# A change to a kernel

A Trainium2 kernel in raw Bass. Each change is traced through the code before it is run; then its result is given, and at the end why.

## The inputs

From the reference program:

~~~python
D_MODEL = 1024
BATCH = 1
SEQ = 256
DEPTH = 2
DEC_BATCH = 8
DEC_SEQ = 8
PAST_LEN = 1024
PAGE_SIZE = 128
N_META = 16
EPS = 1e-6
POOL_WINDOWS = (2, 4, 8, 16)
N_POOL_GROUPS = len(POOL_WINDOWS)
POOL_GROUP = D_MODEL // N_POOL_GROUPS
POOL_BUF = max(POOL_WINDOWS) - 1
N_HEADS = 16
Q_LORA = 384
KV_LORA = 256
QK_NOPE = 64
QK_ROPE = 32
V_HEAD = 64
ROPE_BASE = 10000.0
Q_BLOCK = 128
ATTN_SCALE = (QK_NOPE + QK_ROPE) ** -0.5
D_FF = 2816
N_EXPERTS = 8
TOP_K = 2
N_POOL_LAYERS = (DEPTH + 1) // 2
N_ATTN_LAYERS = DEPTH // 2
kernel_name = 'hybrid_pool_mla_moe_step'
~~~

The reference program's inputs, by name, type and shape:

~~~text
x_prompt: float32 [1, 256, 1024]
x_sample: float32 [8, 8, 1024]
cache_ckv: float32 [1, 81, 128, 256]
cache_kpe: float32 [1, 81, 128, 32]
state_pool: float32 [1, 8, 15, 1024]
page_table: int32 [8, 8]
meta_tokens: float32 [16, 1024]
g_mix: float32 [2, 1024]
g_ffn: float32 [2, 1024]
g_final: float32 [1024]
pool_w: float32 [1, 4, 256, 256]
pool_scale: float32 [1, 1024]
mla_w_in: float32 [1, 1024, 672]
mla_g_q: float32 [1, 384]
mla_g_kv: float32 [1, 256]
mla_w_uq: float32 [1, 384, 1536]
mla_w_uk: float32 [1, 256, 16, 64]
mla_w_uv: float32 [1, 256, 16, 64]
mla_w_o: float32 [1, 1024, 1024]
ffn_w_gate: float32 [1, 1024, 2816]
ffn_w_up: float32 [1, 1024, 2816]
ffn_w_down: float32 [1, 2816, 1024]
moe_w_router: float32 [1, 1024, 8]
moe_b_router: float32 [1, 8]
moe_w_gate: float32 [1, 8, 1024, 2816]
moe_w_up: float32 [1, 8, 1024, 2816]
moe_w_down: float32 [1, 8, 2816, 1024]
~~~

## The kernel

This version passes the check below. Parts that the changes do not touch are left out, as marked.

~~~python
from contextlib import ExitStack
import numpy as np
import concourse.bass as bass
from concourse import mybir
F32 = mybir.dt.float32
F32R = mybir.dt.float32r
BF16 = mybir.dt.bfloat16
I32 = mybir.dt.int32
ALU = mybir.AluOpType
ACT = mybir.ActivationFunctionType
AX = mybir.AxisListType
P = 128
D = 1024
KD = D // P
# ... lines 15 to 72 left out
def landed(i, last=False):
    order = LAST if last else ITER
    slot = (NF + i) % RING
    every = sum(transfers(u) for k, u in enumerate(ITER) if (NF + k) % RING == slot)
    here = sum(transfers(u) for k, u in enumerate(order[:i + 1]) if (NF + k) % RING == slot)
# ... lines 78 to 95 left out
POOL_ORDER = [(0, 0), (1, 0), (0, 1), (1, 1), (2, 0), (2, 1)]
def shape_constants():
# ... lines 98 to 126 left out
    for g, w in enumerate(WINDOWS):
# ... lines 128 to 142 left out
def program(nc, a, o):
# ... lines 144 to 158 left out
    SCR = place("SCR", [P, D], F32)
# ... lines 160 to 240 left out
    QLL = [place(f"QLL{c}", [P, NB, H * NS], F32R, off) for c, off in enumerate((SCR_OFF, S7 + 4 * NPG * KC))]
# ... lines 242 to 251 left out
    CC = [place(f"CC{i}", [P, NPG, KC], F32, off) for i, off in enumerate((S1, S1 + 4 * NPG * KC, S7))]
# ... lines 253 to 257 left out
    CTR = [place(f"CTR{i}", [3 * ROPE, PAST], F32R, off) for i, off in enumerate((S2 + 32768, S5 + 32768))]
# ... lines 259 to 315 left out
    PS = ctx.enter_context(nc.psum_tensor("PS", [P, 8, 512], F32))
# ... lines 317 to 331 left out
    win_in, wuq_in, wukv_in, wo_in = (sem(n) for n in ("win_in", "wuq_in", "wukv_in", "wo_in"))
    cache_in = [sem(f"cache_in{i}") for i in range(3)]
    knew_in = sem("knew_in")
    squares, normed = sem("squares"), sem("normed")
# ... lines 336 to 341 left out
    x_pooled, x_dense, x_mixed, x_added = (sem(n) for n in ("x_pooled", "x_dense", "x_mixed", "x_added"))
# ... lines 343 to 372 left out
    do_mm, do_ev, wo_mm = sem("do_mm"), sem("do_ev"), sem("wo_mm")
# ... lines 374 to 380 left out
    def load_dense(sp, c, slot):
# ... lines 382 to 384 left out
        for g, w in enumerate(("ffn_w_gate", "ffn_w_up")):
# ... lines 386 to 411 left out
    def scaled_half(half):
        weights = PW[:, 4 * half:4 * half + 4, :].rearrange("p (g c) n -> p g c n", c=2)
        scale = PSC[:, half * 512:half * 512 + 512].rearrange("p (g n) -> p g n", g=2)
        return weights, scale.unsqueeze(2).to_broadcast([P, 2, 2, 256])
    @block.sync
    def _(sp):
# ... lines 418 to 421 left out
        for t, (lo, hi) in enumerate(POOL_PARTS):
# ... lines 423 to 439 left out
        sp.wait_ge(x_pooled, NT)
# ... lines 441 to 470 left out
        sp.dma_start(WO[:, :, :], a["mla_w_o"][0].rearrange("(k p) n -> p k n", p=P)).then_inc(wo_in, 16)
# ... lines 472 to 508 left out
    def _(pool):
# ... lines 510 to 526 left out
        for t, (lo, hi) in enumerate(POOL_PARTS):
# ... lines 528 to 562 left out
        for i, t in enumerate(MIXED):
            pool.wait_ge(squares, 3 * NT + i + 1)
            inverse_roots(9 + t, 1, 1, inverse_root)
            if i:
                for k in ((0, 1) if i == 1 else (2,)):
                    t = MIXED[k]
# ... lines 569 to 590 left out
            nc.gpsimd.tensor_copy(GC[:, :], GT[:, bass.ds(j, 1)]).then_inc(gate_picked, 1)
            pool.wait_ge(y_stored, 16 * j + TOKENS_STORED)
            pool.wait_ge(i_y, rows_made)
            nc.gpsimd.tensor_copy(IDXY[:, :], IDS[:, bass.ds(j, 1)]).then_inc(i_iy, 2)
            pool.wait_ge(i_idx, 1)
            pool.wait_ge(i_iy, rows_made)
            pool.indirect_dma_start(XD, bass.IndirectOffsetOnAxis(IDXY[:, 0:1], 0), YS[:, :], None, compute_op=ALU.add)\
                .then_inc(y_stored, 16)
        nc.gpsimd.tensor_copy(GC[:, :], GT[:, bass.ds(before_last, 1)]).then_inc(gate_picked, 1)
        roots_of(4)
        pool.wait_ge(stored, count[0])
        pool.wait_ge(pool_out, 16 * 2)
    @block.scalar
    def _(act):
        link = linker(act, act_step)
        def split_high(dst, src, n, loaded, count):
            act.wait_ge(loaded, count)
            if not (isinstance(n, int) and n < HIGH):
                act.wait_ge(unit_used, n - HIGH + 1)
            nc.scalar.copy(dst, src).then_inc(unit_high, 1)
        def square(n, t, ready, count, before=None, junk=SCR):
            act.wait_ge(ready, count)
            before = t if before is None else before
            if before:
                act.wait_ge(squares, NT * n + before)
            nc.scalar.activation(junk[0:TT, :], X[:, t, :], ACT.Square, scale=1 / 32,
                                 accum_out=SS[:, 3 * n + t:3 * n + t + 1]).then_inc(squares, 1)
        def tile_high(n, t):
            for g in range(2):
                act.wait_ge(turned[n], 2 * t + g + 1)
                nc.scalar.copy(HTH[:, 4 * g:4 * g + 4, t * TT:(t + 1) * TT],
                               PS[:, g, 0:4 * TT].rearrange("p (d t) -> p d t", d=4)).then_inc(turned_act[n], 1)
        def tokens_split(t):
            act.wait_ge(normed, t + 1)
            nc.scalar.copy(HNH[:, t, :], HN[:, t, :]).then_inc(pool_high, 1)
        def pooled(d):
            act.wait_ge(pool_mm, d + 1)
            nc.scalar.copy(DTH[:, d, :], PS[:, d, 0:T]).then_inc(pool_act, 1)
        def pool_weights(c):
            act.wait_ge(pool_table, 4) if c else act.wait_ge(pool_w_scaled, 1)
            nc.scalar.copy(PWH[:, 4 * c:4 * c + 4, :], PW[:, 4 * c:4 * c + 4, :]).then_inc(pool_w_high, 1)
        for h in range(2):
            act.wait_ge(row_spread, h + 1)
            nc.scalar.copy(G[0][:, h * 512:(h + 1) * 512], PS[0:TT, h, :]).then_inc(spread_out, 1)
        square(0, 0, x_in[0], 16 * 3)
        tokens_split(0)
        square(0, 1, x_in[1], 16)
        square(0, 2, x_in[2], 16)
        tokens_split(1)
        tokens_split(2)
        act.wait_ge(pool_in, 16)
        nc.scalar.copy(STH[:, :], ST[:, :]).then_inc(pool_high, 1)
        for d in range(0, KD, 4):
            for i in range(4):
                pooled(d + i)
            pool_weights(d // 4)
        def first_high(u):
            split_high(dense_high(u), dense_raw(0, u), u, dn_in[0] if u == 2 else gu_in[0], 16 if u == 2 else 32)
# ... lines 649 to 656 stand in the diff
        first_high(2)
        def dense_step(c, q, fills, last):
            nxt = (c + 1) % RING_D
            for j in range(2):
                tile = 2 * q + j
                act.wait_ge(gate_mm, tile + 1)
                nc.scalar.activation(SG[:, :], PS[:, 0, 0:T], ACT.Silu).then_inc(silu_done, 1)
                act.wait_ge(act_made, tile + 1)
                nc.scalar.copy(AH[:, j, :], AF[:, :]).then_inc(act_high, 1)
                if last and j == 0:
                    act.wait_ge(win_in, 16)
                    for k in range(KD):
                        nc.scalar.copy(WINH[k][:, :], WIN[:, k, :]).then_inc(wide_high, 1)
                if not last:
                    split_high(dense_high(j), dense_raw(nxt, j), 3 * (q + 1) + j, gu_in[nxt], fills * 32)
            if not last:
                split_high(dense_high(2), dense_raw(nxt, 2), 3 * (q + 1) + 2, dn_in[nxt], fills * 16)
        with act.Fori(0, NC // RING_D) as r:
            for i in range(RING_D):
                dense_step(i, r * RING_D + i, r + 1 + (i + 1) // RING_D, False)
        for c in range(NC // RING_D * RING_D, NC):
            dense_step(c % RING_D, c, (c + 1) // RING_D + 1, c == NC - 1)
        def tile_out(i):
            act.wait_ge(turned[3], 2 * i + 1)
            nc.scalar.copy(HT3[:, i % 2, 0:4, :], PS[:, 0, 0:4 * TT].rearrange("p (d t) -> p d t", d=4))\
              .then_inc(turned_act[3], 1)
        def projected(t):
            act.wait_ge(proj_mm, 2 * t + 1)
            link(nc.scalar.copy(PR[:, t, 0:PROJ // 2], PS[0:TT, 2 + 2 * t, 0:PROJ // 2]))
            act.wait_ge(proj_mm, 2 * t + 2)
            nc.scalar.copy(PR[:, t, PROJ // 2:PROJ], PS[0:TT, 3 + 2 * t, 0:PROJ // 2]).then_inc(proj_out, 1)
            act.wait_ge(proj_out, t + 1)
            act.wait_ge(sq_q, 2 * t) if t else act.wait_ge(squares, 2 * NT + NT)
            nc.scalar.activation(SCR[0:TT, 0:QL], PR[:, t, 0:QL], ACT.Square, scale=float(QL) ** -0.5,
                                 accum_out=SS[:, 15 + t:16 + t]).then_inc(sq_q, 1)
            act.wait_ge(sq_q, 2 * t + 1)
            nc.scalar.activation(SCR[0:TT, 0:KL], PR[:, t, QL:QL + KL], ACT.Square, scale=1 / 16,
                                 accum_out=SS[:, 18 + t:19 + t]).then_inc(sq_q, 1)
        def latent_high(t):
            act.wait_ge(lat_t, 2 * t + 1)
            nc.scalar.copy(CQTH[:, :, t * TT:(t + 1) * TT], PS[:, 0, 0:3 * TT].rearrange("p (n t) -> p n t", n=3))\
              .then_inc(lat_h, 1)
        square(2, 0, x_dense, 1)
        square(2, 1, x_dense, 2)
        tile_high(2, 0)
        square(2, 2, x_dense, 3)
        tile_high(2, 1)
        projected(0)
        act.wait_ge(wuq_in, 16)
        def query_weights_high(k):
            nc.scalar.copy(WUQH[:, k, :], WUQ[:, k, :]).then_inc(wide_high, 1)
        query_weights_high(0)
        tile_high(2, 2)
        query_weights_high(1)
        projected(1)
        query_weights_high(2)
        latent_high(0)
        projected(2)
# ... lines 715 to 747 left out
        def rotary_copy(i):
            act.wait_ge(operand_high, 1)
            nc.scalar.copy(QPS[i * ROPE:(i + 1) * ROPE, :, :], QPS[2 * ROPE:3 * ROPE, :, :].bitcast(F32)).then_inc(operand_high, 1)
        act.wait_ge(qt_dve, H // 2)
        act.wait_ge(qt_act, H // 2)
        nc.scalar.copy(QPS[2 * ROPE:3 * ROPE, :, :].rearrange("p b (h s) -> p h b s", h=H),
                       QTR[NOPE:QH, :, 0:SMP].rearrange("p h (b s) -> p h b s", b=NB)).then_inc(operand_high, 1)
        query_latents_high(0)
        rotary_copy(0)
        query_latents_high(1)
        rotary_copy(1)
        query_latents_high(2)
        act.wait_ge(lat_e, 9)
        nc.scalar.copy(NKH[:, :, :], CKT[:, :, 0:SMP]).then_inc(operand_high, 1)
        query_latents_high(3)
        act.wait_ge(pool_step, 1)
        nc.scalar.activation(SS[:, 24:26], NHALF[:, :], ACT.Exp)
        for i in (0, 2):
            nc.scalar.copy(NKR[i * ROPE:(i + 1) * ROPE, :], KPT[NOPE:QH, 0:SMP]).then_inc(operand_high, 1)
        for g in range(6):
            cache_out(0, g)
        for u in range(NAU + 2):
            if u < NAU:
                act.wait_ge(s_nm, u + 1)
                probs, st = PP[u % 4], RPS[u % 4]
                parts = ((0, P), (P, 3 * P)) if AU[u][0] == "head" else ((0, TP),)
                for i, (lo, hi) in enumerate(parts):
                    nc.scalar.activation(probs[:, lo:hi], probs[:, lo:hi], ACT.Exp, scale=SCALE, bias=st[:, 2 + i:3 + i],
                                         accum_out=st[:, 4 + i:5 + i]).then_inc(s_exp, 2 // len(parts))
            if u >= 2:
                w = u - 2
                act.wait_ge(s_pt, w + 1)
                if AU[w][0] == "head":
                    nc.scalar.copy(PPT[w % 2][:, :], PS[:, 3 + w % 2, 0:384]).then_inc(s_ptc, 2)
                else:
                    nc.scalar.copy(PPT[w % 2][:, 0:256], PS[:, 3 + w % 2, 0:256]).then_inc(s_ptc, 1)
                    nc.scalar.copy(PPT[w % 2][0:16, 256:384], PS[0:16, 3 + w % 2, 256:384]).then_inc(s_ptc, 1)
        for b in range(NB):
            if b + 1 < NB:
                for g in range(3):
                    cache_out(b + 1, g)
            act.wait_ge(d_nm, b + 1)
            nc.scalar.activation(PD[:, 0:PAST], PS[:, 0:2, :].rearrange("p b n -> p (b n)"), ACT.Exp, scale=SCALE,
                                 bias=DS[:, 3:4], accum_out=DS[:, 4:5]).then_inc(d_exp, 1)
            nc.scalar.activation(PD[:, PAST:PAST + NS], DM[:, :], ACT.Exp, scale=SCALE,
                                 bias=DS[:, 3:4], accum_out=DS[:, 5:6]).then_inc(d_exp, 1)
            if b + 1 < NB:
                cache_out(b + 1, 3)
            act.wait_ge(d_pt, 3 * b + 1)
            nc.scalar.copy(PDT[:, 0:4, :].rearrange("p a q -> p (a q)"), PS[:, turn_bank("probs", b, 0), :]).then_inc(d_ptc_act, 1)
            if b + 1 < NB:
                cache_out(b + 1, 4)
                cache_out(b + 1, 5)
            if b:
                latent_out(b - 1)
            if b >= NB - 2:
                square(3, MIXED[b - NB + 2], x_mixed, 2 * (b - NB + 2) + 2, b - NB + 2, JUNK)
        latent_out(NB - 1)
# ... lines 806 to 814 stand in the diff
        def split(j, i, last=False):
            every, here = landed(i, last) if i < NU else landed(i - NU)
            slot = (NF + i) % RING
            split_high(UH[(NF + i) % HIGH][:, :], RAW[slot][:, :], NU * (j + 1) + NF + i, raw_in[slot],
                       16 * (every * (j + i // NU) + here))
        split_first(0)
        split_first(1)
        def tokens_high(m):
            for g in range(2):
                act.wait_ge(i_xt, 2 * m + g + 1)
                nc.scalar.copy(XH[:, 4 * g:4 * g + 4, :].rearrange("p k c -> p (k c)"), PS[:, 6 + g, :]).then_inc(i_xh, 1)
        def gate(c, used):
            act.wait_ge(unit_used, used)
            width = CHUNKS[c][1]
            nc.scalar.activation(EG[:, 0:width], PS[:, 0:2, :].rearrange("p b n -> p (b n)")[:, 0:width], ACT.Silu).then_inc(i_sg, 1)
        def hidden_high(c, j):
            for g in range(2):
                n = 4 if c < 2 or g == 0 else 2
                act.wait_ge(i_t, 6 * j + 2 * c + g + 1)
                nc.scalar.copy(ATH[:, 4 * g:4 * g + n, :].rearrange("p k c -> p (k c)"), PS[:, 6 + g, 0:n * P]).then_inc(i_ath, 1)
        split_first(2)
        act.wait_ge(r_dve, 1)
        nc.scalar.activation(RC[:, 6:8, :], RC[:, 4:6, :], ACT.Exp).then_inc(r_act, 1)
        nc.scalar.activation(YS[:, 0:2], RPS[0][:, 0:2], ACT.Silu).then_inc(i_y, 2)
        tokens_high(0)
        for n in range(NF):
            if n == NF - 2:
                gate(0, NU + NF - 1)
            split_first(n + HIGH) if n + HIGH < NF else split(0, n + HIGH - NF)
        def item(j, last):
            order = LAST if last else ITER
            for i in range(len(order)):
                if last and i == DN0:
                    act.wait_ge(y_stored, 16 * j + TOKENS_STORED)
                if i + HIGH < len(order):
                    split(j, i + HIGH, last)
                elif not last:
                    split(j, i + HIGH)
                if i == 0:
                    hidden_high(0, j)
                elif i == DN0 - 2:
                    gate(1, NU * (j + 1) + NF + DN0 - 1)
                elif i == GU2 - 1:
                    hidden_high(1, j)
                elif i == DN1 - 2:
                    gate(2, NU * (j + 1) + NF + DN1 - 1)
                elif i == DN1 - 1 and not last:
                    tokens_high(j + 1)
                elif i == (GU0 - 2 if last else GU0 - 1):
                    hidden_high(2, j)
                elif i == DN2 - 2 and not last:
                    gate(0, NU * (j + 1) + NF + DN2 - 1)
            act.wait_ge(gate_picked, j + 1)
            if not last:
                act.wait_ge(y_stored, 16 * j + TOKENS_STORED)
            for h in range(2):
                if h == 0 or last:
                    act.wait_ge(back_half, h + 1) if last else act.wait_ge(unit_used, NU * (j + 1) + NF + len(order))
# ... lines 873 to 879 left out
        for t in range(NT):
            square(4, t, x_added, t + 1)
    @block.vector
    def _(dve):
        link = linker(dve, dve_step)
        V_ = nc.vector
        link(V_.memset(ONES[:, :], 1.0))
        link(V_.memset(ZB[:, :], 0.0))
        def norm(n, gain, tiles=range(NT)):
            for t in tiles:
                i = 3 * n + t
                dve.wait_ge(inverse_root, NT * n + t + 1)
                V_.scalar_tensor_tensor(out=HN[:, t, :], in0=X[:, t, :], scalar=RS[:, i:i + 1], in1=gain,
                                        op0=ALU.mult, op1=ALU.mult).then_inc(normed, 1)
        def tile_out(i):
            dve.wait_ge(turned[3], 2 * i + 2)
            V_.tensor_copy(HT3[:, i % 2, 4:8, :], PS[:, 1, 0:4 * TT].rearrange("p (d t) -> p d t", d=4))\
              .then_inc(turned_dve[3], 1)
        def split_low(dst, src, high, n):
            dve.wait_ge(unit_high, n + 1)
            V_.tensor_tensor(dst, src, high.bitcast(F32), ALU.subtract).then_inc(unit_low, 1)
        def tile_low(n, t):
            for g in range(2):
                dve.wait_ge(turned_act[n], 2 * t + g + 1)
                where = (slice(None), slice(4 * g, 4 * g + 4), slice(t * TT, (t + 1) * TT))
                V_.tensor_tensor(HTL[where], PS[:, g, 0:4 * TT].rearrange("p (d t) -> p d t", d=4),
                                 HTH[where].bitcast(F32), ALU.subtract).then_inc(turned_dve[n], 1)
        dve.wait_ge(spread_out, 2)
        def tokens_split(t):
            dve.wait_ge(pool_high, t + 1)
            V_.tensor_tensor(HNL[:, t, :], HN[:, t, :], HNH[:, t, :].bitcast(F32), ALU.subtract).then_inc(pool_low, 1)
        def pooled(d):
            dve.wait_ge(pool_act, d + 1)
            V_.tensor_tensor(DTL[:, d, :], PS[:, d, 0:T], DTH[:, d, :].bitcast(F32), ALU.subtract).then_inc(pool_dve, 1)
        def pool_weights(c):
            dve.wait_ge(pool_w_high, c + 1)
            part = (slice(None), slice(4 * c, 4 * c + 4), slice(None))
            V_.tensor_tensor(PWL[part], PW[part], PWH[part].bitcast(F32), ALU.subtract).then_inc(pool_dve, 1)
        for t in range(NT):
            norm(0, G[0][:, :], (t,))
            tokens_split(t)
        dve.wait_ge(pool_high, NT + 1)
        V_.tensor_tensor(STL[:, :], ST[:, :], STH[:, :].bitcast(F32), ALU.subtract).then_inc(pool_low, 1)
        dve.wait_ge(pool_w_in, 16 * 2)
        weights, scale = scaled_half(0)
        V_.tensor_tensor(weights, weights, scale, ALU.mult).then_inc(pool_w_scaled, 1)
        for d in range(0, KD, 4):
            for i in range(4):
                pooled(d + i)
            pool_weights(d // 4)
        def first_low(u):
            split_low(dense_low(0, u), dense_raw(0, u), dense_high(u), u)
        def add_pooled(t, half):
            dve.wait_ge(pool_y, POOL_ORDER.index((t, half)) + 1)
            cols = slice(half * 512, half * 512 + 512)
            ins = V_.tensor_tensor(X[:, t, cols], X[:, t, cols], PS[0:TT, 2 * t + half, :], ALU.add)
            if half == 0:
                link(ins)
            else:
                ins.then_inc(x_pooled, 1)
# ... lines 940 to 952 stand in the diff
        tile_low(1, 1)
        tile_low(1, 2)
        first_low(1)
        first_low(2)
        def dense_step(c, q, last):
            nxt = (c + 1) % RING_D
            for j in range(2):
                tile = 2 * q + j
                dve.wait_ge(silu_done, tile + 1)
                dve.wait_ge(unit_used, 3 * q + j + 1)
                if j == 0:
                    dve.wait_ge(unit_low, 3 * q + 3)
                else:
                    dve.wait_ge(act_low, tile)
                V_.tensor_tensor(AF[:, :], SG[:, :], PS[:, 1, 0:T], ALU.mult).then_inc(act_made, 1)
                dve.wait_ge(act_high, tile + 1)
                V_.tensor_tensor(AL[:, j, :], AF[:, :], AH[:, j, :].bitcast(F32), ALU.subtract).then_inc(act_low, 1)
                if last and j == 0:
                    for k in range(KD):
                        dve.wait_ge(wide_high, k + 1)
                        V_.tensor_tensor(WINL[:, k, :], WIN[:, k, :], WINH[k][:, :].bitcast(F32), ALU.subtract)\
                          .then_inc(wide_low, 1)
                if not last:
                    split_low(dense_low(nxt, j), dense_raw(nxt, j), dense_high(j), 3 * (q + 1) + j)
            if not last:
                split_low(dense_low(nxt, 2), dense_raw(nxt, 2), dense_high(2), 3 * (q + 1) + 2)
        with dve.Fori(0, NC // RING_D) as r:
            for i in range(RING_D):
                dense_step(i, r * RING_D + i, False)
        for c in range(NC // RING_D * RING_D, NC):
            dense_step(c % RING_D, c, c == NC - 1)
        def dense_in(t):
            dve.wait_ge(dense_done, t + 1) if t < NT - 1 else dve.wait_ge(unit_used, NU)
            for half in range(2):
                cols = slice(half * 512, half * 512 + 512)
                ins = V_.tensor_tensor(X[:, t, cols], X[:, t, cols], PS[0:TT, 2 + 2 * t + half, :], ALU.add)
                if half == 0:
                    link(ins)
            ins.then_inc(x_dense, 1)
        dve.wait_ge(small_in, 16 * 6)
        cos = cn("cos", TT).rearrange("p (t f) -> p t f", t=NT)
        sin = cn("sin", TT).rearrange("p (t f) -> p t f", t=NT)
        def latent(t):
            dve.wait_ge(inverse_root_qk, t + 1)
            dve.wait_ge(proj_out, t + 1)
            V_.scalar_tensor_tensor(out=PR[:, t, 0:QL], in0=PR[:, t, 0:QL], scalar=RS[:, 15 + t:16 + t],
                                    in1=GQ[:, :], op0=ALU.mult, op1=ALU.mult)
            V_.scalar_tensor_tensor(out=KVN[:, t, 0:KL], in0=PR[:, t, QL:QL + KL], scalar=RS[:, 18 + t:19 + t],
                                    in1=GKV[:, :], op0=ALU.mult, op1=ALU.mult)
            x1, x2 = PR[:, t, QL + KL:QL + KL + HALF], PR[:, t, QL + KL + HALF:PROJ]
            V_.tensor_tensor(KR[:, 0, :], x1, cos[:, t, :], ALU.mult)
            V_.tensor_tensor(KR[:, 1, :], x2, sin[:, t, :], ALU.mult)
            V_.tensor_tensor(KR[:, 2, :], x2, cos[:, t, :], ALU.mult)
            link(V_.tensor_tensor(KR[:, 3, :], x1, sin[:, t, :], ALU.mult))
            link(V_.tensor_tensor(KVN[:, t, KL:KL + HALF], KR[:, 0, :], KR[:, 1, :], ALU.subtract))
            V_.tensor_tensor(KVN[:, t, KL + HALF:KV], KR[:, 2, :], KR[:, 3, :], ALU.add).then_inc(latent_ready, 1)
            dve.wait_ge(latent_ready, t + 1)
# ... lines 1010 to 1093 left out
        for u in range(NAU + 4):
            if u < NAU:
# ... lines 1096 to 1099 left out
                for i, (lo, hi, mask) in enumerate(parts):
                    ins = V_.tensor_tensor_reduce(probs[:, lo:hi], PS[:, u % 3, lo:hi], mask, 1.0, LOW, ALU.add, ALU.max,
                                                  st[:, i:i + 1])
                    link(ins)
                V_.tensor_scalar(st[:, 2:2 + len(parts)], st[:, 0:len(parts)], -SCALE, None, ALU.mult).then_inc(s_nm, 1)
            if 1 <= u <= NAU:
                w = u - 1
                probs, st = PP[w % 4], RPS[w % 4]
                parts = ((0, P), (P, 3 * P)) if AU[w][0] == "head" else ((0, TP),)
                dve.wait_ge(s_exp, 2 * w + 2)
                link(V_.reciprocal(st[:, 6:6 + len(parts)], st[:, 4:4 + len(parts)]))
                for i, (lo, hi) in enumerate(parts):
                    V_.tensor_scalar(probs[:, lo:hi], probs[:, lo:hi], st[:, 6 + i:7 + i], None, ALU.mult)\
                      .then_inc(s_norm, 2 // len(parts))
            if u == 1:
                values_out(5)
            if u - 4 in PAIR_DONE:
                p = PAIR_DONE[u - 4]
                dve.wait_ge(s_o, u - 3)
                V_.tensor_copy(OT[:, p, SMP:T], PS[:, 5 + p % 3, 0:TP]).then_inc(s_oc, 1)
        def mix_in(i):
            t, half = MIXED[i // 2], i % 2
            cols = slice(half * 512, half * 512 + 512)
            dve.wait_ge(wo_mm, i + 1)
            V_.tensor_tensor(X[:, t, cols], X[:, t, cols], PS[0:TT, mix_bank(i), :], ALU.add).then_inc(x_mixed, 1)
        def latent_output(b):
            dve.wait_ge(d_o, b + 1)
            V_.tensor_scalar(OL[:, :], PS[:, 7, 0:KL], DS[:, 7:8], None, ALU.mult).then_inc(d_ol, 1)
        for b in range(NB):
            if b:
                latent_output(b - 1)
            dve.wait_ge(d_s, b + 1)
            link(V_.tensor_tensor_reduce(DM[:, :], PS[:, 2, 0:NS], cn("maskd"), 1.0, LOW, ALU.add, ALU.max, DS[:, 0:1]))
            link(V_.tensor_reduce(DS[:, 1:2], PS[:, 0:2, :].rearrange("p b n -> p (b n)"), AX.X, ALU.max))
            link(V_.tensor_tensor(DS[:, 2:3], DS[:, 0:1], DS[:, 1:2], ALU.max))
            V_.tensor_scalar(DS[:, 3:4], DS[:, 2:3], -SCALE, None, ALU.mult).then_inc(d_nm, 1)
            if b + 1 < NB:
                for g in range(4):
                    cache_out(b + 1, g)
            dve.wait_ge(d_exp, 2 * b + 2)
            link(V_.tensor_tensor(DS[:, 6:7], DS[:, 4:5], DS[:, 5:6], ALU.add))
            link(V_.reciprocal(DS[:, 7:8], DS[:, 6:7]))
            dve.wait_ge(d_pt, 3 * b + 2)
            V_.tensor_copy(PDT[:, 4:8, :].rearrange("p a q -> p (a q)"), PS[:, turn_bank("probs", b, 1), :]).then_inc(d_ptc_dve, 1)
            dve.wait_ge(d_pt, 3 * b + 3)
            V_.tensor_copy(PDT[0:NS, 8, :], PS[0:NS, 2, P:2 * P]).then_inc(d_ptc_dve, 1)
            if b + 1 < NB:
                cache_out(b + 1, 4)
                cache_out(b + 1, 5)
            for i in range(4):
                if MIX_UNITS[8 * i + 7] == b:
                    mix_in(i)
        latent_output(NB - 1)
        def norm_mixed(i):
            t = MIXED[i]
            dve.wait_ge(inverse_root, 3 * NT + i + 1)
            V_.scalar_tensor_tensor(out=HN[:, t, :], in0=X[:, t, :], scalar=RS[:, 9 + t:10 + t], in1=G[2][:, :],
                                    op0=ALU.mult, op1=ALU.mult).then_inc(normed, 1)
        dve.wait_ge(later_gain_in, 32)
        dve.wait_ge(stored, 16 * (3 + 2 * NT))
        dve.wait_ge(d_olt, NB)
# ... lines 1161 to 1170 stand in the diff
            split_low(LOWS[n][:, :], RAW[n][:, :], UH[n % HIGH][:, :], NU + n)
        def split(j, i):
            slot = (NF + i) % RING
            split_low(LOWS[slot][:, :], RAW[slot][:, :], UH[(NF + i) % HIGH][:, :], NU * (j + 1) + NF + i)
        def rt(i):
            return RT[:, i, :, :]
        def rc(i):
            return RC[:, i, :]
        def wide(x):
            return x.unsqueeze(2).to_broadcast([TT, NT, NE])
        logits = PS[0:TT, 5, 0:NT * NE].rearrange("p (t e) -> p t e", t=NT)
        hots = RT[:, 2:4, :, :]
        ridx = cn("ridx", TT).unsqueeze(1).to_broadcast([TT, NT, NE])
        link(V_.memset(ONEH[:, :], 1.0))
        link(V_.tensor_copy(UPH[:, :], cn("upper", TT)))
        dve.wait_ge(small_in, 16 * 6)
        dve.wait_ge(r_mm, 1)
        link(V_.tensor_tensor(rt(1), logits, BR[:, :].unsqueeze(1).to_broadcast([TT, NT, NE]), ALU.add))
        def one_hot_of_max(src, dst):
            link(V_.tensor_reduce(rc(0), src, AX.X, ALU.max))
            link(V_.tensor_tensor(rt(6), src, wide(rc(0)), ALU.is_equal))
            link(V_.tensor_tensor(rt(6), rt(6), ridx, ALU.mult))
            link(V_.tensor_reduce(rc(1), rt(6), AX.X, ALU.max))
            link(V_.tensor_tensor(dst, rt(6), wide(rc(1)), ALU.is_equal))
        one_hot_of_max(rt(1), rt(2))
        link(V_.scalar_tensor_tensor(out=rt(4), in0=rt(2), scalar=LOW, in1=rt(1), op0=ALU.mult, op1=ALU.add))
        one_hot_of_max(rt(4), rt(3))
        V_.tensor_tensor(BOTH[:, :, :], rt(2), rt(3), ALU.add).then_inc(diag_made, 1)
        def pick(src, dst):
            for i in range(2):
                ins = V_.tensor_tensor(RT[:, 6 + i, :, :], src, hots[:, i, :, :], ALU.mult)
            link(ins)
            link(V_.tensor_reduce(dst, RT[:, 6:8, :, :], AX.X, ALU.add))
        dve.wait_ge(r_cnt_mm, 1)
        link(V_.tensor_tensor(FL[:, :, :], PS[:, 3, 64:64 + NE].unsqueeze(2).to_broadcast([P, NE, NT]),
                              cn("steps").rearrange("p (e m) -> p e m", e=NE), ALU.is_gt))
        link(V_.tensor_reduce(TO[:, 0, :], FL[:, :, :], AX.X, ALU.add))
        link(V_.tensor_tensor(TR[:, :, :], TO[:, 0:1, :].to_broadcast([P, NE, NE]),
                              cn("tri").rearrange("p (e f) -> p e f", e=NE), ALU.mult))
        link(V_.tensor_reduce(TO[:, 1, :], TR[:, :, :], AX.X, ALU.add))
        link(V_.tensor_tensor(TO[:, 2, :], TO[:, 1, :], TO[:, 0, :], ALU.subtract))
        link(V_.scalar_tensor_tensor(out=rt(9), in0=TO[0:TT, 2:3, :].to_broadcast([TT, NT, NE]), scalar=float(CAP),
                                     in1=PS[0:TT, 3, 0:NT * NE].rearrange("p (t e) -> p t e", t=NT), op0=ALU.mult, op1=ALU.add))
        pick(rt(9), RC[:, 8:10, :])
        pos = RC[:, 8:10, :].rearrange("p i t -> p (i t)")
        link(V_.tensor_tensor(GE[:, :, :], pos.unsqueeze(2).to_broadcast([TT, 2 * NT, MAXI + 2]),
                              cn("slots", TT).unsqueeze(1).to_broadcast([TT, 2 * NT, MAXI + 2]), ALU.is_ge))
        link(V_.tensor_reduce(SB[:, 0, :], GE[:, :, 1:MAXI + 2], AX.X, ALU.add))
        link(V_.scalar_tensor_tensor(out=SB[:, 1, :], in0=SB[:, 0, :], scalar=-float(CAP), in1=pos, op0=ALU.mult, op1=ALU.add))
        V_.tensor_tensor(OB[:, :, :], cn("iota", TT).unsqueeze(1).to_broadcast([TT, 2 * NT, P]),
                         SB[:, 1, :].unsqueeze(2).to_broadcast([TT, 2 * NT, P]), ALU.is_equal)
        link(V_.tensor_tensor(OA[:, :, :], GE[:, :, 0:MAXI + 1], GE[:, :, 1:MAXI + 2], ALU.subtract))
        for i in range(2):
            ins = V_.tensor_tensor(MV[:, i * NT:(i + 1) * NT, :], OA[:, i * NT:(i + 1) * NT, :],
                                   cn("tokens", TT).unsqueeze(2).to_broadcast([TT, NT, MAXI + 1]), ALU.mult)
        ins.then_inc(diag_made, 1)
        dve.wait_ge(r_cnt_mm, 2)
        V_.tensor_copy(IDX[:, :], PS[:, 7, 0:MAXI + 1]).then_inc(i_idx, 1)
# ... lines 1229 to 1265 left out
        for v, part in enumerate((GH[:, :, :].bitcast(F32), GF[:, :, :])):
# ... lines 1267 to 1322 left out
    def _(pe):
        mm = nc.tensor.matmul
        def turn_tile(n, t, before=None):
            before = t if before is None else before
            pe.wait_ge(normed, NT * n + before + 1)
            if before:
                pe.wait_ge(turned_act[n], before * (2 if n < 3 else 1))
                pe.wait_ge(turned_dve[n], before * (2 if n < 3 else 1))
            for d in range(KD):
                ins = nc.tensor.transpose(PS[:, d // 4, d % 4 * TT:(d % 4 + 1) * TT], HN[:, t, d * P:(d + 1) * P],
                                          ident[0:TT, 0:TT])
                if d % 4 == 3:
                    ins.then_inc(turned[n], 1)
# ... lines 1336 to 1385 left out
        for n, (t, half) in enumerate(POOL_ORDER):
# ... lines 1387 to 1391 left out
            for g in (2 * half, 2 * half + 1):
                for c in range(2):
                    d = 2 * g + c
                    ins = three(PS[0:TT, 2 * t + half, g % 2 * 256:(g % 2 + 1) * 256], DTH[:, d, cols], DTL[:, d, cols],
# ... lines 1396 to 1398 left out
        for t in range(NT):
            turn_tile(1, t)
        pe.wait_ge(x_pooled, NT)
        for bank in range(2, 8):
# ... lines 1403 to 1464 left out
        turn_tile(2, 0)
        pe.wait_ge(wide_low, KD)
        project_in(0, 0)
        turn_tile(2, 1)
        project_in(0, 1)
        project_in(1, 0)
        turn_tile(2, 2)
# ... lines 1472 to 1530 left out
        def turn_cache(b, g):
            part, half = g // 2, g % 2
# ... lines 1533 to 1537 left out
            for i in range(4):
                ins = nc.tensor.transpose(PS[0:rows, turn_bank("cache", b, g), i * P:(i + 1) * P],
                                          CC[b % 3][:, 4 * half + i, c0:c0 + rows], ident)
            ins.then_inc(d_ct, 1)
        def values(n):
            (p0, rows), half = KB[n // 2], n % 2
            if 2 <= n < 4:
                pe.wait_ge(v_ev, n - 1)
            for c in range(2):
                ins = mm(PS[0:rows, value_bank(n), :], CKT[:, c, SMP + p0:SMP + p0 + rows],
                         WUV[:, c, half * 512:(half + 1) * 512], start=(c == 0), stop=(c == 1))
# ... lines 1549 to 1579 left out
        def prompt_values(u):
# ... lines 1581 to 1589 left out
            else:
                for i in range(GROUP):
# ... lines 1592 to 1595 left out
                    for kb, (_, kr) in enumerate(KB):
# ... lines 1597 to 1611 left out
        def project_out(i, k):
            t, half = MIXED[i // 2], i % 2
            if k == 0 and 1 <= i < 4:
                pe.wait_ge(x_mixed, i)
            ins = mm(PS[0:TT, mix_bank(i), :], OT[:, k, t * TT:(t + 1) * TT], WO[:, k, half * 512:(half + 1) * 512],
                     start=(k == 0), stop=(k == KD - 1))
            if k == KD - 1:
                ins.then_inc(wo_mm, 1)
        mixed = [0]
        def fill(b, count):
            for _ in range(count):
                assert MIX_UNITS[mixed[0]] == b
                project_out(mixed[0] // KD, mixed[0] % KD)
# ... lines 1625 to 1630 left out
            ins.then_inc(d_olt, 1)
        for b in range(NB):
            pe.wait_ge(d_cte_dve, 6 * b + 6)
            if b == 0:
                pe.wait_ge(ql_ev, 7)
            for n in range(3):
                width = 512 if n < 2 else NS
                if n == 2 and b >= 2:
                    pe.wait_ge(d_olc, b - 1)
                here = slice(n * 512, n * 512 + 512) if n < 2 else slice(b * NS, (b + 1) * NS)
                high, low, rotary = (CTH[b % 2], CTL[b % 2], CTR[b % 2]) if n < 2 else (NKH, NKL, NKR)
                for c in range(2):
                    three(PS[:, n, 0:width], QLH[:, c, b, :], QLL[c][:, b, :], high[:, c, here], low[:, c, here], c == 0, False)
                ins = mm(PS[:, n, 0:width], QPS[:, b, :], rotary[:, here], start=False, stop=True, skip_group_check=True)
            ins.then_inc(d_s, 1)
            if b == 0:
                pe.wait_ge(s_oc, H // 2)
            if b == 1:
                pe.wait_ge(wo_in, 16)
            if b + 1 < NB:
                turn_cache(b + 1, 0)
                turn_cache(b + 1, 1)
                if b:
                    fill(b, 2)
                turn_cache(b + 1, 2)
                turn_cache(b + 1, 3)
                if b:
                    fill(b, 2)
            else:
                fill(b, 5)
            pe.wait_ge(d_exp, 2 * b + 2)
            for n in range(2):
                wait_for_bank("probs", b, n)
                for i in range(4):
                    ins = nc.tensor.transpose(PS[:, turn_bank("probs", b, n), i * P:(i + 1) * P], PD[:, (4 * n + i) * P:(4 * n + i + 1) * P],
                                              ident)
                ins.then_inc(d_pt, 1)
            nc.tensor.transpose(PS[0:NS, 2, P:2 * P], PD[:, PAST:PAST + NS], ident).then_inc(d_pt, 1)
            if b + 1 < NB:
                for g in range(4, 6):
                    turn_cache(b + 1, g)
            else:
                fill(b, 3)
            pe.wait_ge(d_ptc_act, b + 1)
            pe.wait_ge(d_ptc_dve, 2 * b + 2)
            if b:
                latent_turn(b - 1)
            for i in range(NPG):
                mm(PS[:, 7, 0:KL], PDT[:, i, :], CC[b % 3][:, i, 0:KL], start=(i == 0), stop=False)
            mm(PS[:, 7, 0:KL], PDT[0:NS, NPG, :], KNEW[:, b, :], start=False, stop=True).then_inc(d_o, 1)
        pe.wait_ge(d_olc, NB - 1)
        latent_turn(NB - 1)
        pe.wait_ge(d_olc, NB)
        for h in range(H):
            lo = h % 2 * VH
            for c in range(2):
                ins = mm(PS[lo:lo + VH, h // 8, (h // 2 % 4) * SMP:(h // 2 % 4 + 1) * SMP],
                         WUV[:, c, h * VH:(h + 1) * VH], OLT[:, c, h, :], start=(c == 0), stop=(c == 1),
# ... lines 1689 to 1699 stand in the diff
                ins = mm(PS[0:TT, 5, t * NE:(t + 1) * NE], HT3[:, i % 2, k, :], WR[:, k, :],
                         start=(k == 0), stop=(k == KD - 1), skip_group_check=True)
# ... lines 1702 to 1712 stand in the diff
            for s in range(t + 1):
                mm(PS[0:TT, 3, t * NE:(t + 1) * NE], ONEH[:, 0:TT] if s < t else UPH[:, :], BOTH[:, s, :],
                   start=(s == 0), stop=(s == t))
        for s in range(NT):
            ins = mm(PS[:, 3, 64:64 + NE], ONEH[:, :], BOTH[:, s, :], start=(s == 0), stop=(s == NT - 1))
        ins.then_inc(r_cnt_mm, 1)
        def keep_clock(count):
            for _ in range(count):
                nc.tensor.transpose(PS[:, 6, 0:P], ident, ident)
        keep_clock(18)
        pe.wait_ge(diag_made, 2)
        for n in range(2 * NT):
            ins = mm(PS[:, 7, 0:MAXI + 1], OB[:, n, :], MV[:, n, :], start=(n == 0), stop=(n == 2 * NT - 1))
        ins.then_inc(r_cnt_mm, 1)
        def turn_tokens(m):
            pe.wait_ge(i_xn, 16 * (m + 1))
            for g in range(2):
                for d in range(4):
                    ins = nc.tensor.transpose(PS[:, 6 + g, d * CAP:(d + 1) * CAP], XN[:, (4 * g + d) * P:(4 * g + d + 1) * P], ident)
                ins.then_inc(i_xt, 1)
        def turn_hidden(c, j):
            pe.wait_ge(i_a, 3 * j + c + 1)
            for g in range(2):
                for i in range(4 if c < 2 or g == 0 else 2):
                    ins = nc.tensor.transpose(PS[:, 6 + g, i * P:(i + 1) * P], EA[:, (4 * g + i) * P:(4 * g + i + 1) * P], ident)
                ins.then_inc(i_t, 1)
        def unit(u, n, slot, high):
            kind, c, q = u
            pe.wait_ge(unit_low, n + 1)
            off = 0
            if kind == "d":
                for i in range(2):
                    for h in range(2):
                        ins = three(PS[:, 4 + h, :], ATH[:, 2 * q + i, :], ATL[:, 2 * q + i, :], UH[high][:, off:off + 512],
                                    LOWS[slot][:, off:off + 512], c == 0 and q == 0 and i == 0, c == 2 and q == 2 and i == 1)
                        off += 512
            else:
                for k, c0, width in (WIDE if c < 2 else NARROW)[q]:
                    ins = three(PS[:, (0 if kind == "g" else 2) + c0 // 512, 0:width], XH[:, k, :], XL[:, k, :],
                                UH[high][:, off:off + width], LOWS[slot][:, off:off + width], k == 0, k == KD - 1)
                    off += width
            ins.then_inc(unit_used, 1)
        def units(j, order, lo, hi):
            for i in range(lo, hi):
                unit(order[i], NU * (j + 1) + NF + i, (NF + i) % RING, (NF + i) % HIGH)
        keep_clock(28)
        pe.wait_ge(i_idx, 1)
        turn_tokens(0)
        pe.wait_ge(i_xl, 2)
        for n in range(NF):
            unit(FIRST[n], NU + n, n, n % HIGH)
        pe.wait_ge(diag_made, 3)
        for v in range(2):
            for n in range(2 * NT):
                ins = mm(PS[:, 5, 0:MAXI + 1], OB[:, n, :], MG[:, v, n, :], start=(v == 0 and n == 0), stop=(v == 1 and n == 2 * NT - 1),
                         skip_group_check=True)
        ins.then_inc(r_cnt_mm, 1)
# ... lines 1770 to 1834 left out
MIXED = (1, 2, 0)
# ... lines 1836 to 1858 left out
~~~

## The check

Each version is built for the chip and then run in the instruction-level simulator with its race detector on. The run must end, and the outputs must be finite and agree with the reference within bounds. A version can fail by a data race, a semaphore race, a deadlock, NaN or inf, wrong values, a read of memory that it has not written, or a refusal by the build. The simulator fills memory that was never written with NaN and refuses most reads of bytes that still belong to an earlier tile.

## Change 1, to the kernel above

~~~diff
--- before.py
+++ after.py
@@ -649,8 +649,8 @@
         first_high(0)
         square(1, 0, x_pooled, 1)
         square(1, 1, x_pooled, 2)
+        square(1, 2, x_pooled, 3)
         tile_high(1, 0)
-        square(1, 2, x_pooled, 3)
         tile_high(1, 1)
         tile_high(1, 2)
         first_high(1)
@@ -806,9 +806,9 @@
         for g in range(2):
             act.wait_ge(do_mm, g + 1)
             nc.scalar.copy(OT[:, 4 * g:4 * g + 4, 0:SMP], PS[:, g, 0:4 * SMP].rearrange("p (k t) -> p k t", k=4)).then_inc(do_ev, 1)
-        square(3, MIXED[2], x_mixed, 6, 2)
         tile_out(0)
         tile_out(1)
+        square(3, MIXED[2], x_mixed, 6, 2)
         tile_out(2)
         def split_first(n):
             split_high(UH[n % HIGH][:, :], RAW[n][:, :], NU + n, raw_in[n], 16)
@@ -940,13 +940,14 @@
         def norm_pooled(t):
             dve.wait_ge(x_pooled, t + 1)
             norm(1, G[2][:, :], (t,))
-        for n, (t, half) in enumerate(POOL_ORDER):
+        first_low(0)
+        for t, half in POOL_ORDER[:4]:
             add_pooled(t, half)
-            if n == 1:
-                first_low(0)
         dve.wait_ge(gains_in, 16)
         dve.wait_ge(pool_out, 16 * 2)
         norm_pooled(0)
+        for t, half in POOL_ORDER[4:]:
+            add_pooled(t, half)
         norm_pooled(1)
         norm_pooled(2)
         tile_low(1, 0)
@@ -1161,10 +1162,10 @@
         norm_mixed(0)
         norm_mixed(1)
         dve.wait_ge(do_mm, 2)
+        tile_out(0)
+        tile_out(1)
         mix_in(4)
         mix_in(5)
-        tile_out(0)
-        tile_out(1)
         norm_mixed(2)
         tile_out(2)
         def low_first(n):
@@ -1689,11 +1690,8 @@
                          skip_group_check=True)
             if h % 8 == 7:
                 ins.then_inc(do_mm, 1)
-        pe.wait_ge(do_ev, 2)
-        pe.wait_ge(wo_in, 16)
         def route_tile(i):
             t = MIXED[i]
-            turn_tile(3, t, i)
             pe.wait_ge(turned_act[3], i + 1)
             pe.wait_ge(turned_dve[3], i + 1)
             for k in range(KD):
@@ -1702,11 +1700,17 @@
             if i == NT - 1:
                 ins.then_inc(r_mm, 1)
         pe.wait_ge(small_in, 16 * 6)
-        for i in (4, 5):
-            for k in range(KD):
-                project_out(i, k)
+        turn_tile(3, MIXED[0], 0)
+        pe.wait_ge(do_ev, 2)
+        pe.wait_ge(wo_in, 16)
+        for k in range(KD):
+            project_out(4, k)
+        turn_tile(3, MIXED[1], 1)
+        for k in range(KD):
+            project_out(5, k)
         route_tile(0)
         route_tile(1)
+        turn_tile(3, MIXED[2], 2)
         route_tile(2)
         pe.wait_ge(diag_made, 1)
         for t in range(NT):
~~~

### Trace

1. The diff, hunk by hunk.
- ACT, pooled phase: `square(1, 2, x_pooled, 3)` moves ahead of `tile_high(1, 0)`. Touches X, SCR, SS, `squares`, `x_pooled`.
- ACT, after the decode outputs: `square(3, MIXED[2], x_mixed, 6, 2)` moves behind `tile_out(0)` and `tile_out(1)`. Touches SCR, HT3, PSUM bank 0, `turned_act[3]`.
- DVE, pooled phase: `first_low(0)` goes first, then four `add_pooled`, the two waits, `norm_pooled(0)`, then the last two `add_pooled`. Banks 0 to 5, HN, `unit_low`, `x_pooled`, `normed`.
- DVE, late phase: `tile_out(0)` and `tile_out(1)` go ahead of `mix_in(4)` and `mix_in(5)`. Bank 1, the mix banks, HT3, `turned_dve[3]`, `x_mixed`.
- PE: `turn_tile` leaves `route_tile`. The `do_ev` and `wo_in` waits move behind `turn_tile(3, MIXED[0], 0)`, `turn_tile(3, MIXED[1], 1)` goes between the two `project_out` loops, and `turn_tile(3, MIXED[2], 2)` stands before `route_tile(2)`. Banks 0, 1, 5 and the mix banks.

2. Does the earlier `square(1, 2)` close a cycle? DVE reaches `x_pooled` 3 only after `norm_pooled(0)`, which waits for `inverse_root` >= 3+0+1 = 4 (NT = 3, from the three MIXED entries). Could the Pool engine make root 4 only once all three squares are in? Its lines are left out, but the old ACT order had `tile_high(1, 0)` before `square(1, 2)`. That needed `turned[1]` >= 1, hence `normed` >= 4, hence `inverse_root` >= 4, all before the third square. So root 4 cannot need the third square. ACT issues squares 0 and 1 at `x_pooled` 1 and 2, both reached from the first four adds. No cycle there.

3. SCR is the junk output. `act.wait_ge(squares, NT * n + before)` makes the third square wait for 5, so the writes of squares 0 and 1 are complete. `tile_high(1, 0)` then writes HTH after `x_pooled` 3, which stands behind `pool_y` 6, so it is no earlier against the pooling matmuls than that point.

4. `first_low(0)` now runs before any `pool_y` wait. It waits for `unit_high` >= 1, posted by `first_high(0)`, which ACT issues before `square(1, 0)`; the old DVE order also needed it while `x_pooled` was 0. Does the missing `pool_y` >= 2 expose memory? The last `pooled(7)` waited for `pool_act` 8, which follows `pool_mm` 8, so every first-stage pooling matmul has finished. The second stage still reads DTH, DTL and the split weights after `pool_y` 2 for tile 2, so that count released no whole buffer. The placement of `dense_low(0, 0)` is left out.

5. PSUM during the new overlap. `add_pooled(0, ·)` reads banks 0 and 1, `(1, ·)` banks 2 and 3, `(2, ·)` banks 4 and 5. `turn_tile(1, 0)` writes `PS[:, d // 4, ...]`, banks 0 and 1, after `normed` >= 4. DVE posts that after the reads of tile 0, whose second half incremented `x_pooled`; the first half was linked. Banks 4 and 5 are disjoint from the turn.

6. `gains_in` and `pool_out` are now awaited while `x_pooled` is 2. SP has `sp.wait_ge(x_pooled, NT)`. If either DMA were issued behind that wait, DVE could never supply the third increment. The issuing lines are left out, so this stays open and carries no finding.

7. PE's late block. The producer of banks 0 and 1 is
`ins = mm(PS[lo:lo + VH, h // 8, (h // 2 % 4) * SMP:...` with `ins.then_inc(do_mm, 1)` at h = 7 (bank 0) and h = 15 (bank 1). ACT consumes them:
`act.wait_ge(do_mm, g + 1)` then `nc.scalar.copy(OT[:, 4 * g:4 * g + 4, 0:SMP], PS[:, g, 0:4 * SMP]...).then_inc(do_ev, 1)`.
So `do_ev` 2 is the only printed signal that both banks have been read. With SMP = 64 the live columns are 0 to 255 of each bank.

8. After h = 15 the new PE stream is `pe.wait_ge(small_in, 16 * 6)`, then `turn_tile(3, MIXED[0], 0)`, then `pe.wait_ge(do_ev, 2)`. Within the turn, `before` = 0: it waits for `normed` >= 9+0+1 = 10 and skips both `turned_*` waits. d = 0 writes bank 0 columns 0 to TT-1 and d = 4 writes bank 1 from column 0, exactly where the decode outputs lie.

9. Does `small_in` or `normed` 10 imply ACT's copies are done? `small_in` counts input DMAs and was already awaited by DVE before the latents. `normed` 10 comes from `norm_mixed(0)`, preceded on DVE by `later_gain_in`, `stored`, `d_olt` NB and the first mixed root. The DVE wait on `do_mm` 2 stands after `norm_mixed(1)`, and no DVE wait printed there names `do_ev`. The root needs `squares` 10, which ACT issues at b = NB-2, before its `do_mm` waits. None of these lies behind the two copies.

10. The two accesses are therefore unordered: the TensorE transposes into banks 0 and 1, and the ScalarE reads of the same bytes. The bank 1 case is tight: ACT can start that copy only when h = 15 completes, while PE may proceed straight to the transposes. The Trainium skill's PSUM page says that a TensorE write and a ScalarE access to one bank and quadrant at the same time are a collision, and that the hardware does not arbitrate. OT could also receive transposed HN values. The old `pe.wait_ge(do_ev, 2)` before any turn closed this; its new place protects `project_out` and the later turns, but not the first turn.

11. Remaining waits. `turn_tile(3, MIXED[1], 1)` needs `normed` 11 and one increment on each of `turned_act[3]` and `turned_dve[3]`; ACT and DVE both reach `tile_out(0)` without the third tile. DVE's `mix_in(4)` needs `wo_mm` 5, and `mix_in(5)` needs 6, both before PE's routing. ACT's last square at `x_mixed` 6 follows `tile_out(1)`, giving root 12, `normed` 12 and `turn_tile(3, MIXED[2], 2)`. No cycle appears.

12. HT3 slot 0 is rewritten by the third `tile_out`. It waits for `turned[3]` 5 or 6, posted by transposes issued behind `route_tile(0)`; the TensorE page has matmuls completing in program order, so the slot has been read. `route_tile(0)` writes bank 5 after `turned_dve[3]` 1, which no longer implies `mix_in(4)` and `mix_in(5)` are done. Whether this matters depends on `mix_bank`, which is left out.

13. Weighing: steps 8 to 10 give a missing order on every schedule, because no chain from ACT's copies reaches the first turn. The open points in steps 6 and 12 rest on unseen lines. The forecast is that the race detector reports the first transposes of phase 3 against ACT's reads of the decode output in banks 0 and 1.

Verdict before the run: it fails with a data race (chance of passing: 4 in 100).

### Result

The version failed with a data race.

~~~text
PsumBankConflict: PSUM bank conflict (core 0): PE WRITE(PS) and the earlier Activation READ(PS) both use PSUM bank 0, partitions 0-31, and nothing orders them: the earlier instruction is Activation instruction #332 and engine PE is only synchronized with Activation instructions through #331.
Prior Instruction I-2104 : ACT TensorCopy wait:S[do_mm]>=1 out=[dt.float32@OT_152_set:[[2688, 128], [336, 4], [1, 64]]] in=[dt.float32@PS_set:[[4096, 128], [1, 256]]]  update:S[do_ev]++1
Current Instruction I-6475 :  PE Matmult wait:S[normed]>=10 out=[dt.float32@PS_set:[[4096, 128], [1, 112]]] in=[dt.float32@CN_52_set:[[1115, 112], [1, 112]], dt.float32@HN_50_set+1024:[[3072, 112], [1, 128]]] start_tensor_calc=True stop_tensor_calc=True is_transpose=True tile_size=(128, 128) tile_position=(0, 0) 
~~~

## Trying a fix

Steps 8 to 10 found this: PE's I-6475, the `normed` >= 10 transpose of `turn_tile(3, MIXED[0], 0)`, writes bank 0 unordered against ACT's I-2104, instruction #332, whose `do_ev` increment is awaited too late. That wait must precede the first turn, which covers bank 1 too.

~~~diff
--- before.py
+++ after.py
@@ -1701,6 +1701,6 @@
                 ins.then_inc(r_mm, 1)
         pe.wait_ge(small_in, 16 * 6)
+        pe.wait_ge(do_ev, 2)
         turn_tile(3, MIXED[0], 0)
-        pe.wait_ge(do_ev, 2)
         pe.wait_ge(wo_in, 16)
         for k in range(KD):
~~~

With `do_ev` at 2, both ACT copies have finished before any transpose writes bank 0 or 1. ACT posts both counts after `do_mm` alone, so no cycle arises, and the new interleaving stays. The remaining risk is bank 5: `route_tile(0)` no longer follows `mix_in(4)` and `mix_in(5)`, and `mix_bank` is left out. The run got through the pooled phase, which makes a pass likely. Chance of passing: 77 in 100.

The patched version passed the check.

The check found no second fault behind the first; the patched version was not run on a chip. The patch cures the fault, since `do_ev` 2 is posted by the reads themselves. It gives up the overlap of the first phase 3 turn with ACT's copies; the other moves and the later `wo_in` wait stay. The forecast's bank 5 risk rested on the left-out `mix_bank`, and the simulator raised nothing there.

## Why change 1 failed

The rule comes from the check's message and the Trainium skill's PSUM page: two engines may not access one PSUM bank and quadrant without an order between them. Before the change, `pe.wait_ge(do_ev, 2)` stood ahead of every phase 3 turn.

A chip would be exposed too. The PSUM page says overlapping accesses raise `PSUM_COLLISION` with wrong reads, and late reads would copy transposed HN values into OT. Not run on a chip.

The trace in hindsight. The forecast of the trace was right, and by the true cause. Steps 8 and 9 decided it.

Step 7 is too narrow in "the only printed signal that both banks have been read": `turned_act[3]` is posted by ACT copies queued behind both reads, but the first turn skips that wait.

Steps 6 and 12 rested on left-out lines. The patched version keeps the early `gains_in` and `pool_out` waits, and routing that `turned_dve[3]` no longer orders after `mix_in(4)` and `mix_in(5)`. The simulator accepts both there; neither was a named fault. Step 4's open placement of `dense_low(0, 0)` is settled likewise, for the simulator only.

To carry over. When a PSUM write is moved ahead of a wait, find the last access, read or write, by each other engine to that bank and quadrant, and check that a remaining wait, direct or through a chain, orders the write after that access. Check the first trip separately, where a helper's own waits may be skipped.
